# A change to a kernel

A Trainium2 kernel in raw Bass. Each change is traced through the code before it is run; then its result is given, and at the end why.

## The inputs

From the reference program:

~~~python
D_MODEL = 2048
BATCH = 1
SEQ = 256
DEPTH = 1
N_Q_HEADS = 16
N_KV_HEADS = 4
Q_GROUP = N_Q_HEADS // N_KV_HEADS
HEAD_DIM = 128
WINDOW = 128
BLOCK = 128
ATTN_WIDTH = N_Q_HEADS * HEAD_DIM
KV_WIDTH = N_KV_HEADS * HEAD_DIM
SSM_WIDTH = D_MODEL // 2
SSM_GROUP = 16
SSM_GROUPS = SSM_WIDTH // SSM_GROUP
SSM_STATE = 64
DT_MIN = 1e-3
DT_MAX = 1e-1
PEER_HEADS = 8
N_KEYS = 128
N_EXPERTS = N_KEYS * N_KEYS
PEER_QDIM = 256
PEER_HALF = PEER_QDIM // 2
PEER_TOPK = 16
PEER_TOKEN_BLOCK = 128
RMS_EPS = 1e-6
IN_WIDTH = ATTN_WIDTH + 2 * KV_WIDTH + SSM_WIDTH + 2 * D_MODEL
IN_SPLITS = (ATTN_WIDTH, ATTN_WIDTH + KV_WIDTH, ATTN_WIDTH + 2 * KV_WIDTH,
             ATTN_WIDTH + 2 * KV_WIDTH + SSM_WIDTH,
             ATTN_WIDTH + 2 * KV_WIDTH + SSM_WIDTH + D_MODEL)
DEPTH_2 = 2
GRID_W = 64
CTX_LEN = 256
Q_BLOCK = 128
ROPE_THETA = 10000.0
EPS = 1e-6
ALPHA = (2 * DEPTH_2) ** 0.25
BETA = (8 * DEPTH_2) ** -0.25
N_EVEN = (DEPTH_2 + 1) // 2
N_ODD = DEPTH_2 // 2
def setup_inputs(seed=0):
    out = dict(first_inputs(seed))
    for name, value in second_inputs(seed + 1).items():
        if name != "x":
            out[name + "_2"] = value
    return out
def setup_inputs(seed=0):
    import zlib
    import numpy as np
    out = dict(_drawn_inputs(seed))
    spreads = {}
    factors = {'mix_norm_g': 4.524,
     'q_norm_g': 8.0,
     'k_norm_g': 8.0,
     'attn_sink': 5.251,
     'ssm_a_re': 8.0,
     'ssm_b_re': 3.213,
     'ssm_b_im': 3.174,
     'ssm_c_re': 3.206,
     'ssm_c_im': 3.2,
     'ffn_norm_g': 3.051,
     'ctx_2': 8.0,
     'c_ctx_2': 4.546,
     'b_mod_2': 8.0,
     'a_q_norm_2': 8.0,
     'a_w_qb_2': 8.0,
     'a_kv_norm_2': 8.0,
     'a_w_kvb_2': 4.862,
     'c_w_in_2': 3.08,
     'c_q_norm_2': 8.0,
     'c_k_norm_2': 8.0,
     'c_w_out_2': 2.977}
    for name, (base, spread) in spreads.items():
        noise = np.random.default_rng([zlib.crc32(name.encode()), seed]).standard_normal(out[name].shape)
        drawn = base * np.exp(spread * noise) if base else spread * noise
        out[name] = __import__('jax').numpy.asarray(drawn.astype(out[name].dtype))
    for name, factor in factors.items():
        out[name] = (out[name] * factor).astype(out[name].dtype)
    return out
~~~

## The kernel

This version passes the check below. Parts that the changes do not touch are left out, as marked.

~~~python
from contextlib import ExitStack
import concourse.bass as bass
from concourse import mybir
import numpy as np
F32 = mybir.dt.float32
F32R = mybir.dt.float32r
U32 = mybir.dt.uint32
ALU = mybir.AluOpType
ACT = mybir.ActivationFunctionType
AX = mybir.AxisListType.X
P = 128
T = 256
D = 2048
# ... lines 14 to 18 left out
TOPK = 16
PH = 8
SELECT = 8
MLAH = 8
ALPHA = float(4 ** 0.25)
TURN = 6.283185
MAGIC = 12582912.0
NEG = -1e30
LOWEST = -3.4e38
PHASES = [("u", 8), ("v", 4), ("mix", 136), ("gate", 12), ("glu", 16), ("attno", 16),
          ("wout", 16), ("wq", 16),
          ("down0", 64), ("up0", 64), ("down1", 64), ("up1", 64),
          ("lat", 9), ("conv", 32), ("agate", 8), ("mla0", 4), ("mla1", 3), ("aout", 16),
          ("k1", 4), ("v1", 4), ("q1", 16), ("attn1", 16), ("cout", 16)]
D_, M_ = True, False
SLOTS = [(D_, M_, M_), (M_, M_), (D_, M_), (D_, M_), (M_, M_), (D_, M_), (D_, M_), (M_, M_)]
MIXED = {"mix": [t for slot in SLOTS for t in slot]}
MIX = len(MIXED["mix"])
UNITS = 64
G0, N0, A0 = {}, {}, {}
_g = _n = _a = 0
DENSE_AT = []
for _name, _c in PHASES:
    G0[_name], N0[_name], A0[_name] = _g, _n, _a
    _pat = MIXED.get(_name, [True])
    for _t in range(_c):
# ... lines 45 to 51 stand in the diff
VEC, _v = {}, 0
for _name, _c in [("mix_g", 16), ("qg", 1), ("kg", 1), ("sink", 16), ("ffn_g", 16), ("ssm_re", 64),
                  ("ssm_im", 64), ("ssm_ls", 64), ("ssm_d", 8), ("cvec", 32), ("bmod", 96),
                  ("lng", 32), ("lnb", 32), ("convw", 24), ("aqn", 4), ("akvn", 4), ("cqn", 1),
                  ("ckn", 1), ("slope", 16), ("eps", 1), ("halfpi", 1), ("tab", 32)]:
    VEC[_name] = (_v, _c)
    _v += _c
NVEC = (_v + 7) // 8 * 8
CONST = {}
_v = 0
for _name, _c in [("ident", 128), ("ones", 128), ("iota", 128), ("nd", 512), ("rm", 1024),
                  ("rg", 512), ("perm_m", 128), ("perm_g", 128), ("pick", 8)]:
    CONST[_name] = (_v, _c)
    _v += _c
NCONST = _v
def at(c, i, s):
    return c if i is None or s == 0 else i * s + c
class Tile:
    def __init__(self, phase, j, i=None, per=0, dper=None, acc=1, skip=0):
        self.i, self.gs = i, per
        self.ns = per if dper is None else dper
        g0 = G0[phase] + j + skip
        self.slot, self.g0 = g0 % RING, g0
        pat = MIXED.get(phase, [True])
        jd = sum(pat[t % len(pat)] for t in range(j + skip))
        self.n0 = N0[phase] + jd
        self.par = self.n0 % 2
        self.a0 = A0[phase] + (4 * jd if phase.startswith("mla") else jd)
# ... lines 80 to 83 left out
    def bank(self):
        return self.a0 % 4
    def bank_free(self):
        return at(self.a0 // 4 + 1, self.i, self.ns // 4)
    def next(self):
        t = Tile.__new__(Tile)
        t.i, t.gs, t.ns, t.n0 = self.i, self.gs, self.ns, self.n0 + 1
        t.g0 = DENSE_AT[t.n0] if t.n0 < NDENSE else None
        t.slot = t.g0 % RING if t.g0 is not None else None
        t.par = t.n0 % 2
# ... lines 94 to 106 left out
class Loop:
# ... lines 108 to 115 left out
    def __exit__(self, *a):
        if a[0] is None:
# ... lines 118 to 121 left out
def build(nc, stream, vecs, consts, x_in, ctx_in, ssm_b, ssm_c, subkeys, out):
    es = ExitStack()
    with es:
# ... lines 125 to 127 left out
        def place(name, shape, dt, off):
            n = int(np.prod(shape[1:])) * 4
            assert base + off + n <= top, (name, off + n, top - base)
            mem[name] = nc.alloc_sbuf_tensor_at(name, shape, dt, offset=base + off)
            return mem[name]
        K = 1024
# ... lines 134 to 139 left out
        small = place("small", [P, 448], F32, o)
        mods = place("mods", [P, 2, 48, 2], F32, o + 1792)
        Dd = (base + o + 1792 + 768 + 191) // 256 * 256 + 64 - base
        X = place("X", [P, KC, T], F32, Dd)
        h_hi = place("h_hi", [P, KC, T], F32R, Dd + 16 * K)
        h_lo = place("h_lo", [P, KC, T], F32R, Dd + 32 * K)
        qku = place("qku", [P, 28, T], F32, Dd + 48 * K)
        v_tok = place("v_tok", [P, 2, 512], F32, Dd + 76 * K)
        gates = place("gates", [P, 32, T], F32, Dd + 80 * K)
        TA = Dd + 112 * K
        sq = place("sq", [P, 2, 4, T], F32, TA)
        rs = place("rs", [P, 2, T], F32, TA + 8 * K)
        ht = place("ht", [P, KC, T], F32, Dd + 80 * K)
        sq5 = place("sq5", [P, 5, T], F32, TA)
        rq5 = place("rq5", [P, 5, T], F32, TA + 5 * K)
        sco = place("sco", [P, 2, T], F32, TA + 11 * K)
        prt = place("prt", [P, 2, T], F32, TA + 13 * K)
        st = small[:, 16:32]
        cs = small[:, 32:64].rearrange("p (k s) -> p k s", s=2)
        s5_r, s5_fh, s5_fl, s5_kr, s5_ki = (small[:, 64 + 64 * n:128 + 64 * n] for n in range(5))
        s5w = place("s5w", [P, 14, 64], F32, TA + 10 * K)
        b_st = place("b_st", [P, 2, 2, 2, P], F32, Dd + 4 * K)
        c_out = place("c_out", [P, 2, 8, 3, 32], F32, Dd + 8 * K)
        c_st = place("c_st", [P, 2, 8, 32], F32, Dd + 14 * K)
        rot = place("rot", [P, 3, 2, 16, 16], F32, Dd + 80 * K)
        ph = place("ph", [P, 3, 8, 32], F32, Dd + 86 * K)
# ... lines 166 to 173 stand in the diff
        rt = cst[:, _nd:_nd + 512].rearrange("p (a b c) -> p a b c", a=2, b=16)
        ya_hi = place("ya_hi", [P, 8, T], F32R, Dd)
        ya_lo = place("ya_lo", [P, 8, T], F32R, Dd + 8 * K)
        m_lo = place("m_lo", [P, KC, T], F32R, Dd + 48 * K)
        m_hi = place("m_hi", [P, KC, T], F32R, Dd + 96 * K)
        sg = place("sg", [P, 2, 512], F32, Dd + 68 * K)
        HE = P // 2
        ab = place("ab", [P, HE, T], F32, Dd + 48 * K)
        sk = place("sk", [P, 16, P], F32, Dd + 48 * K)
        kt = place("kt", [P, 3, T], F32, TA)
        ix = place("ix", [P, 2, 3, P], F32, TA + 3 * K)
        sv = place("sv", [P, 2, PH, TOPK], F32, TA + 6 * K)
        qs = place("qs", [P, 4, T], F32, TA + 7 * K)
        tv = place("tv", [P, 2, 16, TOPK], F32, TA + 11 * K)
        ti = place("ti", [P, 2, 16, TOPK], F32, TA + 13 * K)
        vv = place("vv", [P, 4, 2, TOPK], F32, TA + 15 * K)
        ii = place("ii", [P, 4, 2, TOPK], U32, TA + 15 * K + 512)
        mt = place("mt", [P, P], F32, TA + 16 * K)
        cand = place("cand", [P, TOPK, TOPK], F32, TA + 7 * K)
        cand2 = place("cand2", [P, TOPK, TOPK], F32, TA + 8 * K)
        eq = place("eq", [P, 2, TOPK, TOPK], F32, TA + 9 * K)
        oh2 = place("oh2", [P, 2, 8, P], F32, TA + 3 * K)
        oh1 = place("oh1", [P, 2, 8, HE], F32, TA + 11 * K)
        wp_hi = place("wp_hi", [P, 2, T], F32R, TA + 3 * K)
        wp_lo = place("wp_lo", [P, 2, T], F32R, TA + 5 * K)
# ... lines 199 to 250 left out
        def C(name, a=0, b=None):
            s, n = CONST[name]
            return cst[:, s + a:s + (n if b is None else b)]
        banks = es.enter_context(nc.psum_tensor("banks", [P, 8, 512], F32))
        def bank(b, n=512, a=0):
            return banks[:, b, a:a + n]
        sems = {}
        def S(name):
            if name not in sems:
                sems[name] = es.enter_context(nc.semaphore(name))
            return sems[name]
        tile_loaded = [S(f"tile_loaded{r}") for r in range(RING)]
        lo_done = [S("lo_done_pool"), S("lo_done_dve")]
        hi_done, mm_done = S("hi_done"), S("mm_done")
        acc_free = [S(f"acc_free{b}") for b in range(4)]
        HALF = BLK // 2
        def hi_split(act, t):
            if t.g0 is None:
                return
            act.wait_ge(tile_loaded[t.slot], t.loaded())
            if t.n0 >= 2:
                act.wait_ge(mm_done, at(DENSE_AT[t.n0 - 2] + 1, t.i, t.gs))
            for h in range(2):
                s = slice(h * HALF, (h + 1) * HALF)
                act.copy(w_hi[:, t.par, s], ring[:, t.slot, s]).then_inc(hi_done, 1)
        def lo_split(eng, t, h):
            if t.g0 is None:
                return
            eng.wait_ge(hi_done, at(2 * t.n0 + 2 - h, t.i, 2 * t.ns))
            s = slice((1 - h) * HALF, (2 - h) * HALF)
            eng.tensor_tensor(w_lo[:, t.par, s], ring[:, t.slot, s], w_hi[:, t.par, s].bitcast(F32),
                              ALU.subtract).then_inc(lo_done[h], 1)
        def wait_weights(pe, t):
# ... lines 284 to 291 stand in the diff
                    before[k]()
                if k == HALF:
                    pe.wait_ge(lo_done[0], at(t.n0 + 1, t.i, t.ns))
                for w, x in ((w_hi, xh), (w_lo, xh), (w_hi, xl)):
                    m = pe.matmul(bank(b, n), w[:, t.par, k], x(k), start=(k == 0 and w is w_hi and x is xh),
                                  stop=(k == BLK - 1 and x is xl))
            m.then_inc(mm_done, 1)
        def xh1(k): return h_hi[:, k]
        def xl1(k): return h_lo[:, k]
        def xm_hi(k): return m_hi[:, k]
        def xm_lo(k): return m_lo[:, k]
        def mix_at(v, n):
            return sum(len(slot) for slot in SLOTS[:v]) + n
        def dense_slot(c0, v):
            return Tile("mix", MIX * c0 + mix_at(v, 0))
        block = es.enter_context(nc.Block())
        @block.sync
        def _(sp):
            for r in range(RING):
                sp.dma_start(ring[:, r], stream[r]).then_inc(tile_loaded[r], 16)
            with sp.Fori(1, NTILES // RING, 1) as i:
                for r in range(RING):
                    sp.wait_ge(mm_done, (i - 1) * RING + (r + 1))
                    sp.dma_start(ring[:, r], stream[i * RING + r]).then_inc(tile_loaded[r], 16)
            for g in range(NTILES // RING * RING, NTILES):
                sp.wait_ge(mm_done, g - RING + 1)
                sp.dma_start(ring[:, g % RING], stream[g]).then_inc(tile_loaded[g % RING], 16)
        @block.scalar
        def _(act):
# ... lines 321 to 342 left out
            def split_hi(src, dst, ready, done, n=4, w=4, b0=0):
                for q in range(n):
                    if ready is not None:
                        act.wait_ge(ready, q + 1 + b0)
                    act.copy(dst[:, w * q:w * q + w], src[:, w * q:w * q + w]).then_inc(done, 1)
            norm_stats(0)
            split_hi(ht, h_hi, S("ht_ready0"), S("h_hi_done0"))
            act.wait_ge(S("ht_ready0"), 4)
            act.dma_start(b_st[:, 0], ssm_b[0]).then_inc(S("b_loaded"), 16)
            act.dma_start(c_st[:], ssm_c[0]).then_inc(S("c_loaded"), 16)
            def tables(c0):
                act.wait_ge(S("phs_ready"), c0 + 1)
                act.activation(tab[c0 % 2][:], ph[:, 0:2], ACT.Sin, scale=TURN).then_inc(S("tab_ready"), 1)
            for j in range(8):
                hi_split(act, Tile("u", j).next())
                if j == 6:
                    tables(0)
            for j in range(4):
                hi_split(act, Tile("v", j).next())
            def mod_out(b):
                act.wait_ge(mm_done, Tile("mix", MIX * (b // 3) + mix_at((1, 4, 7)[b % 3], 1)).done())
                act.copy(mtmp[:], bank(7)).then_inc(S("mod_out"), 1)
            def mod_back(b):
                act.wait_ge(S("mod_turned"), b + 1)
                act.copy(modf[:, 8 * b:8 * b + 8], bank(7, 8)).then_inc(S("mod_read"), 1)
            def mix_out(c0, v):
                t = dense_slot(c0, v)
# ... lines 370 to 379 stand in the diff
            for c0 in range(8):
                if c0 < 7:
                    act.wait_ge(S("bu_done"), 8 * c0 + 1)
                    act.dma_start(b_st[:, 1 - c0 % 2], ssm_b[c0 + 1]).then_inc(S("b_loaded"), 16)
                    act.wait_ge(S("c_made"), c0 + 1)
                    act.dma_start(c_st[:], ssm_c[c0 + 1]).then_inc(S("c_loaded"), 16)
                if c0:
                    mod_back(3 * c0 - 1)
                mix_out(c0, 0)
                hi_split(act, dense_slot(c0, 0).next())
                mod_out(3 * c0)
                mod_back(3 * c0)
                hi_split(act, dense_slot(c0, 2).next())
                if c0:
                    gelu(c0 - 1)
                mix_out(c0, 2)
                mix_out(c0, 3)
                hi_split(act, dense_slot(c0, 3).next())
                if c0 < 7:
                    tables(c0 + 1)
                mod_out(3 * c0 + 1)
                mod_back(3 * c0 + 1)
                hi_split(act, dense_slot(c0, 5).next())
                mix_out(c0, 5)
                mix_out(c0, 6)
                hi_split(act, dense_slot(c0, 6).next())
                mod_out(3 * c0 + 2)
            mod_back(23)
            act.wait_ge(S("rot_ready"), 2 * UNITS)
            act.dma_start(C("nd"), consts[:, _nd:_nd + 512]).then_inc(S("nd_back"), 16)
            gelu(7)
            def squares(g):
                if g:
                    act.wait_ge(S("norm5_done"), g)
                act.activation(sq5[:, 0], qku[:, 16 + g], ACT.Square)
                act.activation(sq5[:, 1:5], qku[:, 4 * g:4 * g + 4], ACT.Square).then_inc(S("sq5_ready"), 1)
# ... lines 416 to 424 left out
            for j in range(12):
                t = Tile("gate", j)
                hi_split(act, t.next())
                if j == 0:
                    act.wait_ge(S("gelu_done"), 8)
                    for q in range(2):
                        act.copy(ya_hi[:, 4 * q:4 * q + 4], qku[:, 20 + 4 * q:24 + 4 * q])\
                            .then_inc(S("ya_hi_done"), 1)
                act.wait_ge(mm_done, t.done())
                act.activation(gates[:, j], bank(t.bank(), T), ACT.Sigmoid).then_inc(acc_free[t.bank()], 1)
# ... lines 435 to 438 left out
            def o_hi(q):
                act.wait_ge(S("o_ready"), 4 * q + 4)
                act.copy(h_hi[:, 4 * q:4 * q + 4], qku[:, 4 * q:4 * q + 4]).then_inc(S("o_hi_done"), 1)
            for h in range(HEADS):
# ... lines 443 to 450 left out
                act.copy(prt[:], bank(6)).then_inc(S("prt_ready"), 1)
                if h % 2:
# ... lines 453 to 457 left out
                    act.activation(sg[:, h // 2 % 2], bank(t.bank()), ACT.Sigmoid).then_inc(S("sg_ready"), 1)
# ... lines 459 to 463 left out
            for j in range(KC):
                hi_split(act, Tile("attno", j).next())
                act.wait_ge(S("merged_ready"), j + 1)
                act.copy(m_hi[:, j], gates[:, j]).then_inc(S("m_hi_done"), 1)
# ... lines 468 to 474 left out
            with act.Fori(0, 4, 1) as i:
                for j in range(4):
# ... lines 477 to 480 left out
                    act.copy(qs[:, j], bank(t.bank(), T)).then_inc(acc_free[t.bank()], 1)
# ... lines 482 to 484 left out
            def up_act(half):
                with act.Fori(0, 16, 1) as i:
                    for j in range(4):
                        hi_split(act, Tile(f"up{half}", j, i, 4).next())
# ... lines 489 to 512 left out
            def mixer_in_hi(n, seqs):
                for q in range(4):
                    act.wait_ge(S("hm_ready"), q + 1 + 4 * n)
                    act.copy(h2_hi[:, 4 * q:4 * q + 4], hm[:, 4 * q:4 * q + 4]).then_inc(S("hm_hi"), 1)
# ... lines 517 to 529 left out
            with act.Fori(0, 8, 1) as i:
# ... lines 531 to 535 left out
                act.copy(cvc[:], bank(tc.bank())).then_inc(S("cvc_ready"), 1)
# ... lines 537 to 546 left out
            for q in range(4):
                act.copy(lh[:, 2 * q:2 * q + 2], lat[:, 2 * q:2 * q + 2]).then_inc(S("lh_done"), 1)
            for hh in range(2):
# ... lines 550 to 562 left out
                for j in range(4):
# ... lines 564 to 576 left out
                    for b in range(2):
                        act.copy(mpt[:, b], bank(b)).then_inc(S("mpt_act"), 1)
            def act_out(name, layer, n):
                act.wait_ge(S("mixed"), 1 + layer)
                src = mx if layer == 0 else q1
                for q in range(4):
                    act.copy(h2_hi[:, 4 * q:4 * q + 4, 0:n], src[:, 4 * q:4 * q + 4]).then_inc(S("mx_hi"), 1)
# ... lines 584 to 649 left out
            for h in range(HEADS):
# ... lines 651 to 658 left out
                act.copy(xt(4, 2), bank(6).rearrange("p (a t) -> p a t", a=2)).then_inc(S("h1pt_act"), 1)
# ... lines 660 to 664 left out
        def _(pool):
# ... lines 666 to 668 left out
            def rotation(u):
# ... lines 670 to 673 left out
                A_ = lambda a: a.unsqueeze(2).to_broadcast([P, 16, 16])
                B_ = lambda a: a.unsqueeze(1).to_broadcast([P, 16, 16])
                if u >= 3:
                    pool.wait_ge(S("pq_ready"), u - 2)
                for f, (p0, p1, p2, p3, op) in enumerate(((ca, cb, sa, sb_, ALU.subtract),
                                                          (sa, cb, ca, sb_, ALU.add))):
# ... lines 680 to 688 left out
            for u in range(UNITS):
# ... lines 690 to 692 left out
                if u + 3 < UNITS:
                    rotation(u + 3)
            for j in range(12):
                lo_split(pool, Tile("gate", j).next(), 0)
# ... lines 697 to 706 left out
            pool.wait_ge(lo_done[1], N0["down0"] + 1)
# ... lines 708 to 714 left out
            def gates_pool(half):
# ... lines 716 to 719 left out
                with pool.Fori(0, 16, 1) as i:
                    for j in range(2):
                        b0 = lambda n: at(2 * 16 * half + j + n, i, 2)
                        ts = bass.ds(i * 16 + 8 * j, 8)
                        gt = kt[:, 2, ts].unsqueeze(2).to_broadcast([P, 8, HE])
# ... lines 725 to 756 left out
        def _(dve):
# ... lines 758 to 771 left out
            L(dve.tensor_scalar(W(8), W(3), MAGIC, MAGIC, ALU.add, ALU.subtract))
            L(dve.tensor_tensor(W(4), W(3), W(8), ALU.subtract))
            L(dve.tensor_scalar(W(9), W(4), 0.25, None, ALU.add))
            L(dve.tensor_scalar(W(8), W(9), MAGIC, MAGIC, ALU.add, ALU.subtract))
            L(dve.tensor_scalar(s5_fh, W(4), MAGIC / 4096, MAGIC / 4096, ALU.add, ALU.subtract))
            L(dve.tensor_tensor(s5_fl, W(4), s5_fh, ALU.subtract))
            dve.tensor_tensor(W(5), W(9), W(8), ALU.subtract).then_inc(S("s5_dve"), 1)
            dve.wait_ge(S("s5_act"), 3)
            L(dve.tensor_tensor(W(8), s5_r, W(7), ALU.mult))
            L(dve.tensor_scalar(W(8), W(8), 1.0, None, ALU.subtract))
# ... lines 782 to 784 left out
            L(dve.tensor_tensor(W(10), W(10), W(11), ALU.add))
# ... lines 786 to 788 left out
            L(dve.tensor_tensor(W(11), W(11), W(12), ALU.add))
# ... lines 790 to 792 left out
            L(dve.tensor_tensor(W(11), W(11), W(12), ALU.subtract))
# ... lines 794 to 801 left out
            def split_lo(src, dst, hi, done_hi, done, n=4, w=4):
                for q in range(n):
                    dve.wait_ge(done_hi, q + 1)
                    s = slice(w * q, w * q + w)
                    dve.tensor_tensor(dst[:, s], src[:, s], hi[:, s].bitcast(F32), ALU.subtract).then_inc(done, 1)
# ... lines 807 to 813 left out
            def cols(a, c0):
                return a[:, 8 * c0:8 * c0 + 8].unsqueeze(2).to_broadcast([P, 8, 32])
            def phases_dve(c0):
                if c0:
                    dve.wait_ge(S("tab_ready"), c0)
                tb = TABV.unsqueeze(1).to_broadcast([P, 8, 32])
                fh, fl = cols(s5_fh, c0), cols(s5_fl, c0)
                L(dve.tensor_tensor(ph[:, 0], fh, tb, ALU.mult))
                L(dve.tensor_scalar(ph[:, 1], ph[:, 0], MAGIC, MAGIC, ALU.add, ALU.subtract))
                L(dve.tensor_tensor(ph[:, 0], ph[:, 0], ph[:, 1], ALU.subtract))
                L(dve.tensor_tensor(ph[:, 1], fl, tb, ALU.mult))
                L(dve.tensor_tensor(ph[:, 0], ph[:, 0], ph[:, 1], ALU.add))
                L(dve.tensor_scalar(ph[:, 1], ph[:, 0], 0.25, None, ALU.add))
                for f in range(2):
                    L(dve.tensor_scalar(ph[:, 2], ph[:, f], MAGIC, MAGIC, ALU.add, ALU.subtract))
                    m = dve.tensor_tensor(ph[:, f], ph[:, f], ph[:, 2], ALU.subtract)
# ... lines 830 to 833 left out
            def coeffs_dve(c0):
# ... lines 835 to 839 left out
                co = c_out[:, c0 % 2]
                L(dve.tensor_tensor(ph[:, 0], c_st[:, 0], kr, ALU.mult))
                L(dve.tensor_tensor(ph[:, 1], c_st[:, 1], ki, ALU.mult))
                L(dve.tensor_tensor(co[:, :, 0], ph[:, 0], ph[:, 1], ALU.subtract))
                L(dve.tensor_tensor(co[:, :, 1], ph[:, 1], ph[:, 0], ALU.subtract))
                L(dve.tensor_tensor(ph[:, 0], c_st[:, 0], ki, ALU.mult))
                L(dve.tensor_tensor(ph[:, 1], c_st[:, 1], kr, ALU.mult))
                L(dve.tensor_tensor(ph[:, 0], ph[:, 0], ph[:, 1], ALU.add))
                dve.tensor_scalar(co[:, :, 2], ph[:, 0], -1.0, None, ALU.mult).then_inc(S("c_made"), 1)
            for j in range(8):
                t = Tile("u", j)
                lo_split(dve, t.next(), 1)
                dve.wait_ge(mm_done, t.done())
                dve.tensor_scalar(qku[:, 20 + j], bank(t.bank(), T), 1.0, None, ALU.mult)\
                    .then_inc(acc_free[t.bank()], 1)
                if j == 4:
                    phases_dve(0)
            for b in range(4):
                dve.wait_ge(acc_free[b], 2)
            dve.sem_inc(S("u_ready"), 1)
            for j in range(4):
                lo_split(dve, Tile("v", j).next(), 1)
                if j == 2:
                    coeffs_dve(0)
            dve.wait_ge(mm_done, Tile("v", 3).done())
            for tt in range(2):
# ... lines 866 to 871 stand in the diff
                r = rot[:, u % 3].rearrange("p f a b -> p f (a b)")
# ... lines 873 to 891 stand in the diff
                dve.wait_ge(S("scanned"), u + 1)
# ... lines 893 to 899 stand in the diff
                dve.wait_ge(S("out_done"), 8 * c0 + 8)
                if c0:
# ... lines 902 to 907 stand in the diff
                c0, v = u // 8, u % 8
                scan(u)
                if v == 1 and c0:
                    y_sum(c0 - 1)
                if u + 1 < UNITS:
                    demod(u + 1)
                remod(u)
                if u + 1 < UNITS:
                    mix_add(u + 1)
                if v in (1, 2, 4, 5, 7):
                    lo_split(dve, dense_slot(c0, (0, 0, 2, 3, 3, 5, 6, 6)[v]).next(), 1)
                if v == 3 and c0 < 7:
                    phases_dve(c0 + 1)
                if v == 6 and c0 < 7:
                    coeffs_dve(c0 + 1)
            y_sum(7)
            def heads_scaled(g):
                dve.wait_ge(S("root5"), g + 1)
                L(dve.reciprocal(rq5[:], rq5[:]))
                dve.scalar_tensor_tensor(qku[:, 16 + g], qku[:, 16 + g], V("kg"), rq5[:, 0], ALU.mult, ALU.mult)
                q = qku[:, 4 * g:4 * g + 4]
                dve.scalar_tensor_tensor(q, q, small[:, 0:1], rq5[:, 1:5], ALU.mult, ALU.mult)\
                    .then_inc(S("qk_ready"), 1)
            for j in range(12):
                lo_split(dve, Tile("gate", j).next(), 1)
                if j == 0:
                    for q in range(2):
                        dve.wait_ge(S("ya_hi_done"), q + 1)
                        dve.tensor_tensor(ya_lo[:, 4 * q:4 * q + 4], qku[:, 20 + 4 * q:24 + 4 * q],
                                          ya_hi[:, 4 * q:4 * q + 4].bitcast(F32), ALU.subtract)\
# ... lines 938 to 940 left out
                if j == 10:
                    dve.wait_ge(S("mod_read"), 24)
                    for layer in range(2):
                        L(dve.tensor_tensor(mods[:, layer], mods[:, layer],
                                            V("bmod", 48 * layer, 48).unsqueeze(2).to_broadcast([P, 48, 2]), ALU.add))
            dve.wait_ge(S("nd_back"), 16)
            def o_read(h):
                dve.wait_ge(S("pv_done"), h + 1)
                dve.tensor_copy(qku[:, h], bank(7, T)).then_inc(S("o_ready"), 1)
            def o_lo(q):
                dve.wait_ge(S("o_hi_done"), q + 1)
                s = slice(4 * q, 4 * q + 4)
                dve.tensor_tensor(h_lo[:, s], qku[:, s], h_hi[:, s].bitcast(F32), ALU.subtract)\
                    .then_inc(S("o_lo_done"), 1)
            for h in range(HEADS):
                t = Tile("glu", h)
                dve.wait_ge(S("scores_done"), h + 1)
                L(dve.scalar_tensor_tensor(sco[:].rearrange("p a t -> p (a t)"), C("nd"), V("slope", h),
                                           bank(4 + h % 2), ALU.mult, ALU.add))
# ... lines 960 to 965 left out
                L(dve.tensor_tensor(st[:, 8:10], st[:, 4:6], st[:, 6:8], ALU.add))
# ... lines 967 to 971 left out
                if h % 2:
# ... lines 973 to 978 left out
                    g = gates[:, 16 + h - 1:16 + h + 1]
# ... lines 980 to 986 left out
            def merged_lo(j):
                dve.wait_ge(S("m_hi_done"), j + 1)
                dve.tensor_tensor(m_lo[:, j], gates[:, j], m_hi[:, j].bitcast(F32), ALU.subtract)\
                    .then_inc(S("m_ready"), 1)
            for j in range(KC):
# ... lines 992 to 996 left out
                dve.tensor_tensor(gates[:, j], gates[:, j], bank(t.bank(), T), ALU.mult)\
                    .then_inc(acc_free[t.bank()], 1)
                dve.wait_ge(acc_free[t.bank()], t.bank_free() + 1)
                dve.tensor_tensor(gates[:, j], gates[:, j], gates[:, 16 + j], ALU.add).then_inc(S("merged_ready"), 1)
# ... lines 1001 to 1004 left out
            with Loop(dve, 4, {}) as i:
                for j in range(4):
# ... lines 1007 to 1010 left out
                    dve.tensor_tensor(x, x, bank(t.bank(), T), ALU.add).then_inc(acc_free[t.bank()], 1)
            dve.wait_ge(mm_done, G0["wq"])
            for b in range(4):
                dve.wait_ge(acc_free[b], 1 + A0["wq"] // 4)
# ... lines 1015 to 1017 left out
            def top16(vals, idx, src, tmp):
                L(dve.max(vals[:, 0:8], src))
                dve.max_index(idx[:, 0:8], vals[:, 0:8], src)
                L(dve.match_replace(tmp, vals[:, 0:8], src, LOWEST))
# ... lines 1022 to 1034 left out
            io16 = C("iota", 0, TOPK).unsqueeze(1).to_broadcast([P, TOPK, TOPK])
            vals, idx = vv[:, 0, 0], ii[:, 0, 0]
            for i in range(PH):
                for tt in range(2):
                    val1, val2, key1, key2 = (a[:, tt, bass.ds(i * 2 + f, 1), :].rearrange("p a k -> p (a k)")
                                      for a in (tv, ti) for f in range(2))
                    rows = lambda a: a.unsqueeze(2).to_broadcast([P, TOPK, TOPK])
                    cols = lambda a: a.unsqueeze(1).to_broadcast([P, TOPK, TOPK])
                    L(dve.tensor_tensor(cand[:], rows(val1), cols(val2), ALU.add))
# ... lines 1044 to 1047 left out
                    for f, kk in ((0, key1), (1, key2)):
                        L(dve.tensor_tensor(eq[:, f], rows(ii[:, 1 + f, 0]), io16, ALU.is_equal))
                        L(dve.tensor_tensor(eq[:, f], eq[:, f], cols(kk), ALU.mult))
                        L(dve.tensor_reduce(vv[:, 1 + f, 0], eq[:, f], AX, ALU.add))
                    L(dve.tensor_scalar(ix[:, tt, 0:2, bass.ds(i * TOPK, TOPK)], vv[:, 1:3, 0], 1.0, None, ALU.mult))
                    L(dve.tensor_scalar(sv[:, tt, i], vals, vals[:, 0:1], None, ALU.subtract))
            dve.sem_inc(S("sel_shifted"), 1)
            dve.wait_ge(S("sel_exp"), 1)
            L(dve.tensor_reduce(mt[:, 0:16], sv[:].rearrange("p a h k -> p (a h) k"), AX, ALU.add))
            L(dve.reciprocal(mt[:, 16:32], mt[:, 0:16]))
            for tt in range(2):
                L(dve.tensor_tensor(ix[:, tt, 2].rearrange("p (h k) -> p h k", k=TOPK), sv[:, tt],
                                    mt[:, 16 + 8 * tt:24 + 8 * tt].unsqueeze(2).to_broadcast([P, PH, TOPK]), ALU.mult))
            dve.sem_inc(S("ix_ready"), 1)
            dve.wait_ge(lo_done[1], N0["down0"] + 4 * SELECT + 1)
# ... lines 1063 to 1073 left out
            def gates_dve(half):
                dve.wait_ge(S("acts_done"), half + 1)
                dve.wait_ge(acc_free[(A0[f"up{half}"] - 1) % 4], (A0[f"up{half}"] - 1) // 4 + 2)
                cnt = lambda b, i, n: at(2 * 16 * half + b + n, i, 4)
                toks = lambda b, i: slice(8 * b, 8 * b + 8) if i is None else bass.ds(i * 32 + 8 * b, 8)
                def onehots(b, i):
                    dve.wait_ge(S("gate_mm"), cnt(b, i, 1))
                    key1 = kt[:, 0, toks(b, i)].unsqueeze(2).to_broadcast([P, 8, HE])
                    io = C("iota", half * HE, half * HE + HE).unsqueeze(1).to_broadcast([P, 8, HE])
                    dve.tensor_tensor(oh1[:, b % 2], key1, io, ALU.is_equal).then_inc(S("oh1_eq"), 1)
                    key2 = kt[:, 1, toks(b, i)].unsqueeze(2).to_broadcast([P, 8, P])
                    io = C("iota").unsqueeze(1).to_broadcast([P, 8, P])
# ... lines 1086 to 1102 left out
            def up_dve(half):
                with Loop(dve, 16, {}) as i:
                    for j in range(4):
                        t = Tile(f"up{half}", j, i, 4)
                        e = lambda n: at(64 * half + j + n, i, 4)
                        dve.wait_ge(mm_done, at(G0[f"up{half}"] + j - 1, i, 4))
# ... lines 1109 to 1111 left out
                        dve.tensor_tensor(wp_lo[:, j % 2], ab[:, i * 4 + j], wp_hi[:, j % 2].bitcast(F32),
                                          ALU.subtract).then_inc(S("wp_ready"), 1)
                        lo_split(dve, t.next(), 1)
                dve.wait_ge(mm_done, G0[f"up{half}"] + 64)
                for b in range(8):
                    x = X[:, 2 * b:2 * b + 2]
                    dve.tensor_tensor(x, x, bank(b).rearrange("p (a t) -> p a t", a=2), ALU.add)\
# ... lines 1119 to 1127 left out
            for layer in range(2):
                L(dve.tensor_scalar(mods[:, layer, 16:32], mods[:, layer, 16:32], 1.0, None, ALU.add))
            dve.wait_ge(S("ctx_loaded"), 16)
            def mixer_in(n, xs):
                for q in range(4):
                    for k in range(4 * q, 4 * q + 4):
                        for s_ in range(2):
                            m = dve.tensor_scalar(hm[:, k, s_ * T:(s_ + 1) * T], xs(k, s_), md(n, 1, k, s_),
                                                  md(n, 0, k, s_), ALU.mult, ALU.add)
                    m.then_inc(S("hm_ready"), 1)
                for q in range(4):
                    s_ = slice(4 * q, 4 * q + 4)
                    dve.wait_ge(S("hm_hi"), q + 1 + 4 * n)
                    dve.tensor_tensor(h2_lo[:, s_], hm[:, s_], h2_hi[:, s_].bitcast(F32), ALU.subtract)\
# ... lines 1142 to 1151 left out
            def rotate(x, swapped, tabs, a, n, scratch):
                L(dve.tensor_tensor(scratch, swapped, C(tabs, a, a + n), ALU.mult))
                L(dve.tensor_tensor(x, x, C(tabs, 0, n), ALU.mult))
                L(dve.tensor_tensor(x, x, scratch, ALU.add))
# ... lines 1156 to 1166 left out
            with Loop(dve, 8, {chain: 6}) as i:
# ... lines 1168 to 1180 left out
                L(dve.scalar_tensor_tensor(a, cvu[:, :, 4:4 + T], w(1), a, ALU.mult, ALU.add))
                L(dve.scalar_tensor_tensor(a, cvu[:, :, 5:5 + T], w(2), a, ALU.mult, ALU.add))
# ... lines 1183 to 1192 left out
            for q in range(4):
                dve.wait_ge(S("lh_done"), q + 1)
                s_ = slice(2 * q, 2 * q + 2)
                dve.tensor_tensor(ll[:, s_], lat[:, s_], lh[:, s_].bitcast(F32), ALU.subtract)\
# ... lines 1197 to 1237 left out
            def dve_out(name, layer, n):
                src = mx if layer == 0 else q1
                for q in range(4):
                    dve.wait_ge(S("mx_hi"), q + 1 + 4 * layer)
                    s_ = slice(4 * q, 4 * q + 4)
                    dve.tensor_tensor(h2_lo[:, s_, 0:n], src[:, s_], h2_hi[:, s_, 0:n].bitcast(F32), ALU.subtract)\
                        .then_inc(S("mx_ready"), 1)
                dve.wait_ge(S("xx_scaled"), 4 + 4 * layer)
                def step(j, i, k):
# ... lines 1247 to 1249 left out
                    for s_ in range(n // T):
                        x = XX[:, k, s_ * T:(s_ + 1) * T]
                        gcol = md(layer, 2, k, s_) if i is None else mdd(layer, 2, k, s_)
                        m = dve.scalar_tensor_tensor(x, bank(t.bank(), T, s_ * T), gcol, x, ALU.mult, ALU.add)
# ... lines 1254 to 1260 left out
                for b in range(4):
                    e = A0[name] + 16 - 4 + b
# ... lines 1263 to 1265 left out
                for q in range(4):
                    x = XX[:, 4 * q:4 * q + 4, 0:n]
                    dve.tensor_tensor(x, x, lnm[:, 0:n].unsqueeze(1).to_broadcast([P, 4, n]), ALU.subtract)\
# ... lines 1269 to 1271 left out
                for q in range(4):
# ... lines 1273 to 1276 left out
                    for k in range(4 * q, 4 * q + 4):
                        x = XX[:, k, 0:n]
                        m = dve.tensor_scalar(x, x, V("lnb", 16 * layer + k), None, ALU.add)
# ... lines 1280 to 1298 left out
            def rope_dve(nrm, swapped, a, b, final):
                L(dve.tensor_tensor(a, swapped, C("rg", T, 2 * T), ALU.mult))
                L(dve.tensor_tensor(b, nrm, C("rg", 0, T), ALU.mult))
                return dve.tensor_tensor(final, a, b, ALU.add)
# ... lines 1303 to 1366 left out
        def _(pe):
# ... lines 1368 to 1376 left out
            with pe.Fori(0, 2, 1) as i:
                for j in range(4):
                    dense(pe, Tile("u", j, i, 4), xh1, xl1)
            def bu(u):
# ... lines 1381 to 1383 left out
                if u >= 2:
                    pe.wait_ge(S("bu_free"), u - 1)
                j, d = v // 2, v % 2
                s_ = slice(32 * j, 32 * j + 32)
                for f in range(2):
                    m = pe.matmul(bank(4 + u % 2, T, f * T), b_st[s_, c0 % 2, d, f], qku[s_, 20 + c0],
                                  start=True, stop=True)
                m.then_inc(S("bu_done"), 1)
            for j in range(4):
                t = Tile("v", j)
                wait_weights(pe, t)
                for tt in range(2):
                    o = Tile("v", tt)
                    if j == 0:
                        pe.wait_ge(acc_free[o.bank()], o.bank_free())
# ... lines 1399 to 1411 left out
                    m = pe.matmul(banks[32 * j:32 * j + 32, 7, :], csp[:, 4 * (q % 4) + j], ring[:, t.slot, 4 * j:4 * j + 4],
                                  start=(q % 4 == 0), stop=(q % 4 == 3))
                m.then_inc(mm_done, 1)
            def mod_turn(b):
                pe.wait_ge(S("mod_out"), b + 1)
                for n in range(4):
                    m = pe.matmul(bank(7, 2, 2 * n), mtmp[:, n * P:(n + 1) * P], C("pick", 0, 2), start=True, stop=True)
                m.then_inc(S("mod_turned"), 1)
            def ssm_out(u):
                c0, v = u // 8, u % 8
                j = v // 2
                pe.wait_ge(S("pq_ready"), u + 1)
                if v == 0 and c0:
                    pe.wait_ge(S("y_ready"), c0)
                for n, (sel, f, z) in enumerate(((0, 0, 0), (2, 0, 1), (2, 1, 0), (1, 1, 1))):
                    m = pe.matmul(banks[32 * j:32 * j + 32, 6, 0:T], c_out[:, c0 % 2, v, sel], pq[:, u % 2, f, z],
                                  start=(v % 2 == 0 and n == 0), stop=(v % 2 == 1 and n == 3))
                m.then_inc(S("out_done"), 1)
            pe.wait_ge(S("csp_ready"), 1)
            q = 0
            for u in range(UNITS):
                c0, v = u // 8, u % 8
                if u + 1 < UNITS:
                    bu(u + 1)
                if v in (0, 2, 5) and q:
                    mod_turn(q // 4 - 1)
# ... lines 1438 to 1454 stand in the diff
                        pe.wait_ge(S("root5"), j // 2)
                    for a in range(2):
                        pe.matmul(bank(4 + a), C("ones"), sq5[:, 1 + 2 * a:3 + 2 * a], start=True, stop=True)
                    pe.matmul(bank(6, T), C("ones"), sq5[:, 0], start=True, stop=True).then_inc(S("norm5_done"), 1)
            def scores(h):
                if h == 0:
                    pe.wait_ge(S("qk_ready"), 4)
                for b in range(2):
                    m = pe.matmul(bank(4 + h % 2, T, b * T), qku[:, h, b * P:(b + 1) * P], qku[:, 16 + h // GROUP],
                                  start=True, stop=True)
                m.then_inc(S("scores_done"), 1)
            def probs_turn(h):
                pe.wait_ge(S("prb_ready"), h + 1)
                for kc in range(2):
                    for b in range(2):
                        m = pe.transpose(bank(6, P, kc * T + b * P), sco[:, b, kc * P:(kc + 1) * P], C("ident"))
                m.then_inc(S("ptr_done"), 1)
            def values(h):
                pe.wait_ge(S("prt_ready"), h + 1)
                if h:
                    pe.wait_ge(S("o_ready"), h)
                for kc in range(2):
                    m = pe.matmul(bank(7, T), v_tok[:, kc, h // GROUP * P:(h // GROUP + 1) * P], prt[:, kc],
                                  start=(kc == 0), stop=(kc == 1))
                m.then_inc(S("pv_done"), 1)
            scores(0)
            pe.wait_ge(S("ya_ready"), 2)
            for h in range(HEADS):
                t = Tile("glu", h)
                wait_weights(pe, t)
                pe.wait_ge(acc_free[t.bank()], t.bank_free())
# ... lines 1486 to 1501 left out
            for j in range(KC):
                dense(pe, Tile("attno", j), xh1, xl1, before={4 * n: o_wait(n + 1) for n in range(4)} if j == 0 else {})
            for j in range(4):
                dense(pe, Tile("wout", j), xm_hi, xm_lo,
                      before={4 * n: m_wait(4 * n + 4) for n in range(4)} if j == 0 else {})
            with pe.Fori(0, 3, 1) as i:
                for j in range(4):
                    dense(pe, Tile("wout", j, i, 4, skip=4), xm_hi, xm_lo)
# ... lines 1510 to 1513 left out
            def sub_scores(j, i):
                pe.wait_ge(acc_free[Tile("wq", j).bank()], at(A0["wq"] // 4 + (A0["wq"] % 4 + j) // 4 + 2, i, 1))
# ... lines 1516 to 1523 left out
            with pe.Fori(0, 4, 1) as i:
                for j in range(4):
                    dense(pe, Tile("wq", j, i, 4), xh1, xl1)
# ... lines 1527 to 1529 left out
            with pe.Fori(0, 16, 1) as i:
                for j in range(4):
                    dense(pe, Tile("down0", j, i, 4), xh1, xl1)
# ... lines 1533 to 1549 left out
            def up_pe(half):
                pe.wait_ge(S("gates_in"), 32 * (half + 1))
                for b in range(4):
                    a = A0[f"up{half}"] + b
                    pe.wait_ge(acc_free[a % 4], a // 4 + 1)
                def tile(j, i, first):
                    t = Tile(f"up{half}", j, i, 4, skip=0 if first else 4)
# ... lines 1557 to 1572 left out
            with pe.Fori(0, 16, 1) as i:
                for j in range(4):
                    dense(pe, Tile("down1", j, i, 4), xh1, xl1)
# ... lines 1576 to 1581 left out
            for j in range(9):
                dense(pe, Tile("lat", j), xh2, xl2, N2)
# ... lines 1584 to 1589 left out
            with pe.Fori(0, 8, 1) as i:
                for j in range(4):
                    dense(pe, Tile("conv", j, i, 4), xh2, xl2, N2)
            with pe.Fori(0, 2, 1) as i:
                for j in range(4):
                    dense(pe, Tile("agate", j, i, 4), xh2, xl2, N2)
# ... lines 1596 to 1660 left out
            def pe_out(name, layer, n):
                pe.wait_ge(S("mx_ready"), 4 + 4 * layer)
                xh, xl = (lambda k: h2_hi[:, k, 0:n]), (lambda k: h2_lo[:, k, 0:n])
                with pe.Fori(0, 4 if layer == 0 else 3, 1) as i:
                    for j in range(4):
                        dense(pe, Tile(name, j, i, 4), xh, xl, n)
                if layer:
                    for j in range(4):
                        dense(pe, Tile(name, 12 + j), xh, xl, n)
# ... lines 1670 to 1680 left out
            for j in range(4):
                dense(pe, Tile("k1", j), xh2, xl2, N2)
            def v1_tile(j):
                t = Tile("v1", j)
                wait_weights(pe, t)
                for tt in range(4):
                    o = Tile("v1", tt)
                    if j == 0:
                        pe.wait_ge(acc_free[o.bank()], o.bank_free())
# ... lines 1690 to 1715 left out
            for h in range(HEADS):
                dense(pe, Tile("q1", h), xh, xl)
# ... lines 1718 to 1729 left out
            dense(pe, Tile("attn1", 0), xh, xl)
# ... lines 1731 to 1733 left out
            for h in range(HEADS):
                if h + 1 < HEADS:
                    dense(pe, Tile("attn1", h + 1), xh, xl)
# ... lines 1737 to 1753 left out
def lay_out(inp):
    f = np.float32
    A = {k: np.asarray(v) for k, v in inp.items()}
# ... lines 1757 to 1771 left out
    parts += [np.stack([next(d) if p else next(q) for p in 8 * MIXED["mix"]]), w[32:44]]
# ... lines 1773 to 1776 left out
    up = A["peer_up"][0].reshape(P, P, D)
    parts += [down[0:64], up[0:64], down[64:], up[64:]]
# ... lines 1779 to 1882 left out
~~~

## The check

Each version is built for the chip and then run in the instruction-level simulator with its race detector on. The run must end, and the outputs must be finite and agree with the reference within bounds. A version can fail by a data race, a semaphore race, a deadlock, NaN or inf, wrong values, a read of memory that it has not written, or a refusal by the build. The simulator fills memory that was never written with NaN and refuses most reads of bytes that still belong to an earlier tile.

## Change 1, to the kernel above

~~~diff
--- before.py
+++ after.py
@@ -45,7 +45,7 @@
         if _pat[_t % len(_pat)]:
             DENSE_AT.append(_g)
             _n += 1
-            if not _name.startswith("up"):
+            if not _name.startswith("up") and _name != "mix":
                 _a += 4 if _name.startswith("mla") else 1
         _g += 1
 NTILES, NDENSE = _g, _n
@@ -166,8 +166,7 @@
         tab0 = place("tab0", [P, 2, 8, 32], F32, Dd + 89 * K)
         us2 = place("us2", [P, T], F32, Dd + 91 * K)
         pq = place("pq", [P, 2, 2, 2, T], F32, TA)
-        td = place("td", [P, 2, 2, T], F32, TA + 8 * K)
-        scn = place("scn", [P, 2, T], F32, TA + 12 * K)
+        td = place("td", [P, 2, T], F32, TA + 8 * K)
         tab1 = place("tab1", [P, 2, 8, 32], F32, TA + 14 * K)
         tab = [tab0, tab1]
         _nd = CONST["nd"][0]
@@ -284,8 +283,9 @@
             for h in range(2):
                 pe.wait_ge(lo_done[h], at(t.n0 + 1, t.i, t.ns))
         def dense(pe, t, xh, xl, n=T, b=None, before={}):
-            b = t.bank() if b is None else b
-            pe.wait_ge(acc_free[b], t.bank_free())
+            if b is None:
+                b = t.bank()
+                pe.wait_ge(acc_free[b], t.bank_free())
             pe.wait_ge(lo_done[1], at(t.n0 + 1, t.i, t.ns))
             for k in range(BLK):
                 if k in before:
@@ -370,10 +370,10 @@
                 d = 5 * c0 + (0, 2, 3, 5, 6).index(v)
                 act.wait_ge(mm_done, t.done())
                 if d < 20:
-                    m = act.copy(qku[:, d], bank(t.bank(), T))
+                    m = act.copy(qku[:, d], bank(d % 2, T))
                 else:
-                    m = act.activation(gates[:, d - 8], bank(t.bank(), T), ACT.Sigmoid)
-                m.then_inc(acc_free[t.bank()], 1)
+                    m = act.activation(gates[:, d - 8], bank(d % 2, T), ACT.Sigmoid)
+                m.then_inc(S("mix_read"), 1)
             def gelu(c0):
                 act.wait_ge(S("y_ready"), c0 + 1)
                 act.activation(qku[:, 20 + c0], us2[:], ACT.Gelu).then_inc(S("gelu_done"), 1)
@@ -866,6 +866,8 @@
                 t = Tile("v", tt)
                 dve.tensor_copy(v_tok[:, tt], bank(t.bank())).then_inc(acc_free[t.bank()], 1)
                 dve.sem_inc(acc_free[Tile("v", 2 + tt).bank()], 1)
+            crossed = bank(2).rearrange("p (z t) -> p z t", z=2)
+            scanned = bank(3).rearrange("p (z t) -> p z t", z=2)
             def turned(u, a):
                 return a[:, :, ::-1] if u % 2 else a
             def demod(u):
@@ -873,19 +875,19 @@
                 dve.wait_ge(S("rot_ready"), 2 * (u + 1))
                 dve.wait_ge(S("bu_done"), u + 1)
                 src = turned(u, bank(4 + u % 2).rearrange("p (f t) -> p f t", f=2))
-                dve.tensor_tensor(td[:, 1], src, r[:, 1:2].to_broadcast([P, 2, T]), ALU.mult)
+                dve.tensor_tensor(td[:], src, r[:, 0:1].to_broadcast([P, 2, T]), ALU.mult)
                 if u:
                     dve.wait_ge(S("scanned"), u)
-                dve.tensor_tensor(td[:, 0], src, r[:, 0:1].to_broadcast([P, 2, T]), ALU.mult).then_inc(S("bu_free"), 1)
+                dve.tensor_tensor(crossed, src, r[:, 1:2].to_broadcast([P, 2, T]), ALU.mult).then_inc(S("bu_free"), 1)
             def mix_add(u):
                 dve.wait_ge(S("bu_free"), u + 1)
-                dve.tensor_tensor(td[:, 0, 0], td[:, 0, 0], td[:, 1, 1], ALU.add)
-                dve.tensor_tensor(td[:, 0, 1], td[:, 0, 1], td[:, 1, 0], ALU.subtract).then_inc(S("td_ready"), 1)
+                dve.tensor_tensor(crossed[:, 1], td[:, 0], crossed[:, 1], ALU.add)
+                dve.tensor_tensor(crossed[:, 0], td[:, 1], crossed[:, 0], ALU.subtract).then_inc(S("td_ready"), 1)
             def scan(u):
                 dve.wait_ge(S("td_ready"), u + 1)
                 dec = s5_r[:, u:u + 1].to_broadcast([P, T])
                 for z in range(2):
-                    m = dve.tensor_tensor_scan(scn[:, z], dec, td[:, 0, z], 0.0, ALU.mult, ALU.add)
+                    m = dve.tensor_tensor_scan(scanned[:, z], dec, crossed[:, 1 - z], 0.0, ALU.mult, ALU.add)
                 m.then_inc(S("scanned"), 1)
             def remod(u):
                 r = rot[:, u % 3].rearrange("p f a b -> p f (a b)")
@@ -893,7 +895,7 @@
                 if u >= 2:
                     dve.wait_ge(S("out_done"), u - 1)
                 for f in range(2):
-                    m = dve.tensor_tensor(turned(u, pq[:, u % 2, f]), scn[:], r[:, f:f + 1].to_broadcast([P, 2, T]),
+                    m = dve.tensor_tensor(turned(u, pq[:, u % 2, f]), scanned, r[:, f:f + 1].to_broadcast([P, 2, T]),
                                           ALU.mult)
                 m.then_inc(S("pq_ready"), 1)
             def y_sum(c0):
@@ -902,6 +904,8 @@
                     dve.wait_ge(S("gelu_done"), c0)
                 dve.scalar_tensor_tensor(us2[:], qku[:, 20 + c0], V("ssm_d", c0), bank(6, T), ALU.mult, ALU.add)\
                     .then_inc(S("y_ready"), 1)
+            for b in (2, 3):
+                dve.wait_ge(acc_free[b], A0["gate"] // 4)
             demod(0)
             mix_add(0)
             for u in range(UNITS):
@@ -1438,17 +1442,23 @@
                 for n, is_dense in enumerate(SLOTS[v]):
                     t = Tile("mix", MIX * c0 + mix_at(v, n))
                     if is_dense:
-                        dense(pe, t, xh1, xl1)
+                        d = t.n0 - N0["mix"]
+                        if d < 2:
+                            pe.wait_ge(acc_free[d], A0["gate"] // 4)
+                        else:
+                            pe.wait_ge(S("mix_read"), d - 1)
+                        dense(pe, t, xh1, xl1, b=d % 2)
                     else:
                         mod_tile(t, q)
                         q += 1
                 if u:
                     ssm_out(u - 1)
             mod_turn(23)
+            pe.wait_ge(S("mix_read"), 40)
             for j in range(12):
+                if j == 2:
+                    ssm_out(UNITS - 1)
                 dense(pe, Tile("gate", j), xh1, xl1)
-                if j == 0:
-                    ssm_out(UNITS - 1)
                 if j % 2 == 1 and j < 8:
                     pe.wait_ge(S("sq5_ready"), j // 2 + 1)
                     if j > 1:
~~~

### Trace

**Step 1, the hunks.**
1. "mix" no longer adds to `_a`, so every later A0 drops by 40.
2. `td` becomes [P,2,T]; `scn` goes.
3. `dense` waits on `acc_free` only if `b is None`.
4. `mix_out` reads bank d%2 and increments `mix_read`.
5. `crossed` is bank 2, `scanned` bank 3.
6. `demod`, `mix_add` and `scan` use them.
7. `remod` reads `scanned`.
8. DVE waits on `acc_free[2]` and `[3]` at `A0["gate"] // 4`.
9. PE: mix dense tiles go to banks 0/1 with new waits; a `mix_read` 40 wait is added; `ssm_out(UNITS - 1)` moves from after gate tile 0 to before gate tile 2.

**Step 2, counts.** SLOTS holds 5 dense and 12 mod tiles, 17 per c0, so there are 40 dense mix tiles. A0: u=0, v=8, mix=12, gate=12 (formerly 52). 40 is 10 per bank, and the mix reads no longer increment `acc_free`, so later `bank_free()` values fall by 10 along with the counts. The bank numbers (mod 4) are unchanged. `t.a0` of a mix tile no longer matters, since `b` is given. For gate tile 0, `bank_free()` = 12//4+1 = 4.

**Step 3, values of `acc_free`.** The first u tile waits for 0//4+1 = 1, so one increment precedes it; where it comes from is in lines left out. The u reads add 2 per bank, giving 3. The v phase adds one each: `dve.tensor_copy(v_tok[:, tt], bank(t.bank())).then_inc(acc_free[t.bank()], 1)` for banks 0 and 1, and `sem_inc` for banks 2 and 3. The final value is 4, which agrees with gate's 4.

**Step 4, DVE on banks 2 and 3.** The wait is for 3. The last user of those banks was u tiles 6 and 7, whose reads bring the count to 3, and v accumulates only in banks 0 and 1 (a0 8 and 9). The last reads are covered by the later chain waits in `coeffs_dve(0)`, so DVE may write there; the count 3 alone does not show them, because the v phase's `sem_inc` is counted too.

**Step 5, the SSM arithmetic.** td = src·r0 and crossed = src·r1. Then crossed[1] = td[0]+crossed[1], the old td[0,0]; crossed[0] = td[1]−crossed[0], the old td[0,1]. `scan` takes `crossed[:, 1 - z]`, so z=0 gets index 1. The values match. The in-place updates touch different halves, and each reads the element it writes.

**Step 6, operands.** Each instruction has at most one tensor input from PSUM: `demod` has src in PSUM and r in SBUF; `mix_add` has td in SBUF; `scan` has dec in SBUF; `remod` has r in SBUF. The Trainium skill's PSUM page allows one PSUM tensor input and fp32 writes. `td` is 2 KiB at TA+8K, inside its former range.

**Step 7, DVE self-ordering.** `demod(u+1)` writes td after `scan(u)` waited for `td_ready` u+1, so the read in `mix_add(u)` is done. It writes crossed after `wait_ge(S("scanned"), u)`, with u+1 in place of u, so `scan(u)` has finished. `scan` rewrites `scanned` after `remod(u-1)` read it. What stands between them is the next `demod`'s wait on `scanned` u, which concerns the scan only; both are streaming DVE instructions in queue order, exactly the write-after-read form `scn` had.

**Step 8, `mix_read`.** ACT alone increments it. d=2 waits for 1, d=39 for 38: two reads back, same bank. The wait for 40 precedes gate tiles. These waits are exact.

**Step 9, the first mix tile.** For d=0 PE waits `pe.wait_ge(acc_free[d], A0["gate"] // 4)`, that is `acc_free[0]` ≥ 3. Does 3 include DVE's read of v from bank 0? PE had already waited for `o.bank_free()` = 8//4+1 = 3 before v wrote that bank, so the second wait for 3 says nothing new. The v read brings 4; before the change the mix tile waited for 12//4+1 = 4.

**Step 10, can something else order it?** At u=0 PE issues `bu(1)`, which has no `bu_free` wait as u<2; no `mod_turn`, since q=0; then dense d=0. `ssm_out` comes only from u=1. Dense waits for `lo_done[1]` ≥ 13, and DVE gives that in `lo_split(dve, Tile("v", j).next(), 1)` at j=3, before its `wait_ge(mm_done, Tile("v", 3).done())` and before the copies of banks 0 and 1. ACT's `hi_split` of that tile depends on `mm_done` of v tile 2 only. The producer of `csp_ready` is left out, but no DVE line between the v copies and the unit loop increments it, and the printed ACT code there does not either. So PE's matmul into bank 0 is unordered with DVE's read of bank 0. The timing is close too: DVE does `coeffs_dve(0)` and the lo split late, that split releases PE, and DVE's next work is the copy. The same bank and quadrants are touched by two engines, the case the skill's PSUM page calls a collision. This is a data race. The d=1 tile, at v=2, follows `ssm_out(0)`, which waited for `pq_ready`; that comes after the copies, so bank 1 is ordered.

**Step 11, the moved `ssm_out(63)`.** Gate tiles 2 and 3 use banks 2 and 3, so `pq_ready` 64 protects them. Can PE get to j=2? Dense gate tile 1 needs DVE's lo half. In the unit loop DVE splits five per c0, the `.next()` of each dense slot, the last of which is gate tile 0 (at u=63). Gate tile 1 is split by `lo_split(dve, Tile("gate", j).next(), 1)` with j=0, after `y_sum(7)`. That call waits `out_done` ≥ 64, and the 64th increment is `ssm_out(63)`, which PE now issues after gate tile 1. PE waits for DVE at gate tile 1, and DVE waits for PE in `y_sum(7)`: a cycle on every schedule. Formerly the call followed gate tile 0 and preceded tile 1.

**Step 12, weighing.** There are two faults. The bank 0 race lies at the start of the mix phase, about 136 tiles before the deadlock, and no printed wait orders it on any schedule. The deadlock is equally certain but is reached only after unit 63. With the race detector on, the unordered write at d=0 should be reported first; if the detector lets it by, the run stops at gate tile 1. The forecast is a data race on PSUM bank 0, with the hang as the runner-up.

Verdict before the run: it fails with a data race (chance of passing: 2 in 100).

### Result

The version failed with a data race.

~~~text
PsumBankConflict: PSUM bank conflict (core 0): DVE READ(banks) and the earlier PE WRITE(banks) both use PSUM bank 0, partitions 0-31, and nothing orders them: the earlier instruction is PE instruction #514 and engine DVE is only synchronized with PE instructions through #498.
Prior Instruction I-9092 :  PE Matmult out=[dt.float32@banks_set:[[4096, 128], [1, 256]]] in=[dt.float32r@h_hi_57_set+1024:[[4096, 128], [1, 256]], dt.float32r@w_lo_51_set+512:[[4096, 128], [1, 128]]] start_tensor_calc=False stop_tensor_calc=False tile_size=(128, 128) tile_position=(0, 0) 
Current Instruction I-3917 : DVE TensorCopy wait:S[mm_done]>=12 out=[dt.float32@v_tok_60_set:[[1024, 128], [1, 512]]] in=[dt.float32@banks_set:[[4096, 128], [1, 512]]]  update:S[acc_free0]++1
~~~

## Trying a fix

Steps 9 and 10 found it: DVE's v copy (wait `mm_done` 12, update `acc_free0`) meets PE #514, synchronized only through #498, because d=0 waits for 3, not 4. Step 11's cycle goes too, and DVE's banks 2 and 3 wait counts all four.

~~~diff
--- before.py
+++ after.py
@@ -906,5 +906,5 @@
                     .then_inc(S("y_ready"), 1)
             for b in (2, 3):
-                dve.wait_ge(acc_free[b], A0["gate"] // 4)
+                dve.wait_ge(acc_free[b], A0["gate"] // 4 + 1)
             demod(0)
             mix_add(0)
@@ -1445,5 +1445,5 @@
                         d = t.n0 - N0["mix"]
                         if d < 2:
-                            pe.wait_ge(acc_free[d], A0["gate"] // 4)
+                            pe.wait_ge(acc_free[d], A0["gate"] // 4 + 1)
                         else:
                             pe.wait_ge(S("mix_read"), d - 1)
@@ -1457,5 +1457,5 @@
             pe.wait_ge(S("mix_read"), 40)
             for j in range(12):
-                if j == 2:
+                if j == 1:
                     ssm_out(UNITS - 1)
                 dense(pe, Tile("gate", j), xh1, xl1)
~~~

Count 4 puts the first mix tiles after both v copies. DVE's own wait finds its `sem_inc` already issued, so 4 cannot hang. `ssm_out(63)` now precedes gate tile 1, so `y_sum(7)` can finish, and still precedes the tiles that write banks 2 and 3. The remaining risk is left-out code using the old counts, or DVE's in-place PSUM work; the two-bank waits look free of cycles. Chance of passing: 87 in 100.

The patched version passed the check.

The run confirms that the patched version passes in the simulator; it was not run on a chip. No run tested a hunk alone, so step 11's hang and the need for the DVE wait are not proven. The PE wait cures the race at d=0; at d=1 it adds more order than needed, since step 10 orders bank 1. The move of `crossed` and `scanned` into banks 2 and 3 is kept, while `ssm_out(UNITS - 1)` is back in its old place, after gate tile 0 and before gate tile 1. That 4 cannot hang rests on a left-out first increment.

## Why change 1 failed

A wait for a count that the bank's last writer had already required orders nothing after that writer. Before the change the first mix tile's `t.bank_free()` was one higher than the v tile's and included DVE's copy; `A0["gate"] // 4` equals the v tile's own count. On a chip, by the Trainium skill's PSUM page, a PE write and a VectorE read on one bank and quadrant at the same time raise an error, the read mostly gets wrong data, and here the accumulator could be overwritten before it is read.

The trace in hindsight. Steps 9 and 10 decided it, with the right pair, bank and count. Step 7 has a false sentence: the `demod` wait on `scanned` u does not stand between `remod(u-1)` and `scan(u)`, because the loop issues `demod(u)` before `remod(u-1)`; what stands there is `mix_add(u)` with its `bu_free` wait, and `scan(u)`'s own wait on `td_ready`. The step's conclusion, that the write-after-read form is the one `scn` had, is unaffected.

Step 10 has one false phrase: `hi_split` "depends on `mm_done` of v tile 2 only"; it also waits for `tile_loaded`, which changes nothing.

Step 3 inferred the starting 1 from the first u tile's wait, its source being left out, and step 10 left the producer of `csp_ready` open; the message settles that nothing orders the pair.

Step 11's cycle is sound on the printed lines, but the failing run stopped earlier, so that hang was not run. The patched version does not have it, because `ssm_out(UNITS - 1)` precedes gate tile 1 there.

To carry over. When a counted bank-release wait is replaced by a hand-written constant, recount the increments up to and including the last read of that bank; a value that the bank's last writer had already waited for orders nothing after that writer.
